# A change to a kernel

A Trainium2 kernel in raw Bass. Each change is traced through the code before it is run; then its result is given, and at the end why.

## The inputs

From the reference program:

~~~python
D_MODEL = 1024
BATCH = 1
SEQ = 1024
DEPTH = 2
N_META = 16
BLOCK = 128
WINDOW = 128
A_HEADS = 8
A_KV_HEADS = 2
A_HEAD_DIM = 64
A_WIDTH = A_HEADS * A_HEAD_DIM
B_HEADS = 8
B_NOPE_DIM = 64
B_ROPE_DIM = 32
B_V_DIM = 64
B_WIDTH = B_HEADS * B_V_DIM
Q_LORA_RANK = 256
KV_LORA_RANK = 128
MIX_WIDTH = A_WIDTH + B_WIDTH
IN_SIZES = (A_WIDTH, A_KV_HEADS * A_HEAD_DIM, A_KV_HEADS * A_HEAD_DIM, A_WIDTH,
            Q_LORA_RANK, KV_LORA_RANK, B_ROPE_DIM, B_WIDTH)
IN_WIDTH = 2 * A_WIDTH + 2 * A_KV_HEADS * A_HEAD_DIM + Q_LORA_RANK + KV_LORA_RANK + B_ROPE_DIM + B_WIDTH
N_BUCKETS = 32
MAX_DISTANCE = 128
ROPE_THETA = 10000.0
EPS = 1e-6
kernel_name = "hymba_swa_mla_hybrid_encoder"
_drawn_inputs = setup_inputs
def setup_inputs(seed: int = 0) -> dict:
    key = jax.random.key(seed)
    ks = jax.random.split(key, 16)
    f32 = jnp.float32
    nrm = lambda k, s, sc: jax.random.normal(k, s, f32) * sc
    gain = lambda k, s: 1.0 + 0.1 * jax.random.normal(k, s, f32)
    return {
        "x": nrm(ks[0], (BATCH, SEQ, D_MODEL), 1.0),
        "meta_tokens": nrm(ks[1], (N_META, D_MODEL), 1.0),
        "rel_bias_table": nrm(ks[2], (N_BUCKETS, A_HEADS), 0.5),
        "norm_in": gain(ks[3], (DEPTH, D_MODEL)),
        "w_in": nrm(ks[4], (DEPTH, D_MODEL, IN_WIDTH), D_MODEL ** -0.5),
        "sink_a": nrm(ks[5], (DEPTH, A_HEADS), 0.5),
        "norm_q_lat": gain(ks[6], (DEPTH, Q_LORA_RANK)),
        "w_uq": nrm(ks[7], (DEPTH, Q_LORA_RANK, B_HEADS * (B_NOPE_DIM + B_ROPE_DIM)), Q_LORA_RANK ** -0.5),
        "norm_kv_lat": gain(ks[8], (DEPTH, KV_LORA_RANK)),
        "w_ukv": nrm(ks[9], (DEPTH, KV_LORA_RANK, B_HEADS * (B_NOPE_DIM + B_V_DIM)), KV_LORA_RANK ** -0.5),
        "norm_out_a": gain(ks[10], (DEPTH, A_WIDTH)),
        "norm_out_b": gain(ks[11], (DEPTH, B_WIDTH)),
        "w_out": nrm(ks[12], (DEPTH, MIX_WIDTH, D_MODEL), MIX_WIDTH ** -0.5),
        "norm_final": gain(ks[13], (D_MODEL,)),
    }
def setup_inputs(seed=0):
    import zlib
    import numpy as np
    out = dict(_drawn_inputs(seed))
    spreads = {}
    factors = {'sink_a': 8.0}
    for name, (base, spread) in spreads.items():
        noise = np.random.default_rng([zlib.crc32(name.encode()), seed]).standard_normal(out[name].shape)
        drawn = base * np.exp(spread * noise) if base else spread * noise
        out[name] = __import__('jax').numpy.asarray(drawn.astype(out[name].dtype))
    for name, factor in factors.items():
        out[name] = (out[name] * factor).astype(out[name].dtype)
    return out
~~~

## The kernel

This version passes the check below. Parts that the changes do not touch are left out, as marked.

~~~python
import numpy as np
import concourse.bass as bass
from concourse import mybir
F32 = mybir.dt.float32
F32R = mybir.dt.float32r
ALU = mybir.AluOpType
ACT = mybir.ActivationFunctionType
AX = mybir.AxisListType
ds = bass.ds
P = 128
D = 1024
KD = D // P
SEQ = 1024
META = 16
L = META + SEQ
DEPTH = 2
NB = SEQ // P
TILES = NB + 1
CH = 348
NC = 3
LP = NC * CH
HEADS = 8
GROUPS = 2
GH = HEADS // GROUPS
DH = 64
ROPE = 32
NOPE = 64
QD = NOPE + ROPE
# ... lines 29 to 32 left out
START = 6
MASKED = -1e30
WTILES = 34
W_LAT, W_HEAD, W_GATE, W_OUT = 6, 10, 18, 26
WIDE = WTILES - 1 - HEADS
MLA_SCALE = float(QD) ** -0.5
COL_K, COL_V, COL_GA, COL_CQ, COL_KR, COL_GB = 512, 640, 768, 1280, 1664, 1696
STATS = 15
ROOTS = 9
# ... lines 42 to 44 left out
def tok(t):
    return (0, META) if t == 0 else (META + P * (t - 1), P)
def kcol(t):
    return 0 if t == 0 else KPAD + P * (t - 1)
def build(nc, tokens_t, rel_bias_table, sinks, gains_in, gains_latent, gains_out, gain_final, w_narrow, w_wide,
          w_heads, rotary, bucket_onehot, identity, out):
    cursor = [16512]
    def sb(name, shape, dt):
        n = int(np.prod(shape[1:])) * 4
        t = nc.alloc_sbuf_tensor_at(name, shape, dt, offset=cursor[0])
        cursor[0] += (n + 31) // 32 * 32
        assert cursor[0] <= nc.sbuf_usable_end, (name, cursor[0])
        return t
    HY = sb("residual_or_outputs", [P, KD, LP], F32)
    UH = sb("act_hi", [P, KD, LP], F32R)
    UL = sb("act_lo", [P, KD, LP], F32R)
    WR = sb("w_raw_tile", [P, KD, P], F32)
    WH = [sb(f"w_hi_{i}", [P, KD, P], F32R) for i in range(2)]
    WL = [sb(f"w_lo_{i}", [P, KD, P], F32R) for i in range(2)]
    IDR = sb("ident", [P, P], F32R)
    GIN = sb("gain_in", [P, DEPTH, KD], F32)
    GLAT = sb("gain_latents", [P, DEPTH, 3], F32)
    GOUT = sb("gain_out", [P, DEPTH, KD], F32)
    GFIN = sb("gain_final", [P, KD], F32)
    EPSC = sb("eps", [P, 1], F32)
    VA = [sb("v_ones_0", [P, TILES, P], F32)]
    MZ = sb("neg_max_cols", [P, QD + TILES], F32R)
# ... lines 72 to 79 left out
    RST = sb("rstd", [P, CH], F32)
# ... lines 81 to 86 left out
    VTW = PW[0:DH].rearrange("p s n -> p (s n)")
    NUM = sb("win_outputs", [P, 512], F32)
    DEN = sb("win_denominators", [P, 512], F32)
    QDUP = sb("win_q_hi_twice", [P, GH, LP], F32R)
    QLO = sb("win_q_lo_negmax", [DH + 1, GH, LP], F32R)
    KS = sb("win_k_hi_over_lo", [P, KPAD + SEQ], F32R)
# ... lines 93 to 99 left out
    MZW = sb("win_neg_max_cols", [P, GH, DH + 1], F32R)
    MX = sb("win_max", [P, GH], F32)
    MX2 = sb("win_max_meta", [P, GH], F32)
    TTS = sb("win_max_scratch", [P, 2, META + 3 * P], F32)
    cursor[0] = base
    LH = sb("latent_hi", [P, 3, LP], F32R)
    LL = sb("latent_lo", [P, 3, LP], F32R)
# ... lines 107 to 114 stand in the diff
    VT = sb("values_t", [P, LP], F32)
    ROT = sb("rotary_table", [P, LP], F32)
# ... lines 117 to 129 stand in the diff
    out_mem = dict(sq=[sb(f"out_squares_{i}", [P, 4, CH], F32) for i in range(NC)],
                   ss=[sb(f"out_square_sums_{i}", [P, CH], F32) for i in range(NC)])
    ps = nc.alloc_psum_tensor("banks", [P, 8, 512], F32)
    hd = nc.dram_tensor("residual_spill", (P, KD, LP), F32, kind="Internal").ap()
# ... lines 134 to 157 left out
    st_sq, st_ss, st_ms, st_rt, st_rst = (sem(n) for n in ("st_sq", "st_ss", "st_ms", "st_rt", "st_rst"))
    u_norm, u_hi, u_lo_dve, u_lo_pool = (sem(n) for n in ("u_norm", "u_hi", "u_lo_dve", "u_lo_pool"))
    n_sq, n_acc = sem("next_squares"), sem("next_sums")
    w_hi, w_split = sem("w_hi"), sem("w_split")
# ... lines 162 to 165 left out
    we_done, we_max, we_neg, we_row, we_evac = (sem(n) for n in ("we_done", "we_max", "we_neg", "we_row", "we_evac"))
    w_out, w_recip, w_norm = sem("w_out"), sem("w_recip"), sem("w_norm")
    lat_done, lat_used, lat_norm, lat_hi, lat_lo = (sem(n) for n in ("lat_done", "lat_used", "lat_norm", "lat_hi", "lat_lo"))
    mla_init = sem("mla_init")
    kr_rot, kr_add, kr_hi, kr_lo = (sem(n) for n in ("kr_rot", "kr_add", "kr_hi", "kr_lo"))
    q_done, q_used, q_add, q_hi, q_lo = (sem(n) for n in ("q_done", "q_used", "q_add", "q_hi", "q_lo"))
    k_done, k_used, k_hi = sem("k_done"), sem("k_used"), sem("k_hi")
    v_done, v_copied = sem("v_done"), sem("v_copied")
    m_est, m_max, m_row, m_evac = sem("m_est"), sem("m_max"), sem("m_row"), sem("m_evac")
# ... lines 175 to 183 left out
    FIRST_TILE = [sum(len(band(i)) for i in range(b)) for b in range(TILES + 1)]
    WS = FIRST_TILE[TILES]
    def three(pe, out_ap, ah, al, bh, bl, start=True, stop=True):
        pe.matmul(out_ap, ah, bh, start=start, stop=False)
        pe.matmul(out_ap, al, bh, start=False, stop=False)
        return pe.matmul(out_ap, ah, bl, start=False, stop=stop)
    def chunk(c):
        return slice(CH * c, CH * (c + 1))
    def key_pieces(c):
        if c == 0:
# ... lines 194 to 199 stand in the diff
        return ((0, 1), (2, 3), (), ())[i] if len(band(b)) < 4 else ((0, 1), (2,), (3,), ())[i]
    block_ctx = nc.Block()
    block = block_ctx.__enter__()
    @block.sync
    def _(sp):
# ... lines 205 to 211 left out
        for dst, src in ((GIN, gains_in), (GLAT, gains_latent), (GOUT, gains_out), (GFIN, gain_final)):
# ... lines 213 to 215 left out
        sp.nop(nofuse=True)
# ... lines 217 to 219 left out
        def weights(n, dst, src):
            sp.wait_ge(w_split, START + n)
            sp.nop(nofuse=True)
            sp.dma_start(dst, src).then_inc(dma_w, 16)
        def wide(l, idx, i):
            weights(WTILES * l + idx, WR[:], w_wide[ds(WIDE * l + i, 1)].rearrange("a p k n -> p (a k) n"))
# ... lines 226 to 228 left out
        with sp.Fori(0, DEPTH) as l:
            def load_bias(g):
# ... lines 231 to 235 left out
                for dst, start, parts, n in (
# ... lines 237 to 245 left out
                    sp.dma_start(dst, skew(g, start, parts, n)).then_inc(dma_bias, 16)
            sp.wait_ge(const_pool, START + 7)
            sp.nop(nofuse=True)
            for g in range(GROUPS):
                wide(l, 3 * g, g)
                wide(l, 3 * g + 1, 2 + 2 * g)
                if g == 0:
                    sp.wait_ge(u_norm, START + 6 * l + 6)
                    sp.nop(nofuse=True)
# ... lines 255 to 263 stand in the diff
            with sp.Fori(0, HEADS) as h:
                weights(WTILES * l + W_HEAD + h, WR[:, 0:3, :],
                        w_heads[ds(8 * l + h, 1)].rearrange("a p k n -> p (a k) n"))
# ... lines 267 to 291 left out
    def _(pool):
# ... lines 293 to 297 left out
        pool.nop(nofuse=True)
        pool.memset(VA[0][0:KM, 0, 0:DH], 0.0).then_inc(const_pool, 1)
        pool.wait_ge(const_pool, START + 4)
        pool.nop(nofuse=True)
        pool.memset(TBL[32:33, :], 1.0).then_inc(const_pool, 1)
        pool.wait_ge(const_pool, START + 5)
        pool.nop(nofuse=True)
# ... lines 305 to 307 left out
        pool.nop(nofuse=True)
        pool.memset(WR[:, :, DH:P], 0.0).then_inc(const_pool, 1)
        def split(n, slot, nk, done, count, cols=P):
# ... lines 311 to 319 left out
        pool.nop(nofuse=True)
        with pool.Fori(0, DEPTH) as l:
            def wsplit(idx, slot, nk, done, count, cols=P):
                split(WTILES * l + idx, slot, nk, done, count, cols)
# ... lines 324 to 335 left out
            for ap, v in ((BTM[0:KM], MASKED), (BM0[:], MASKED), (MZW[:].bitcast(F32), 0.0),
                          (KS[:, 0:KPAD].bitcast(F32), 0.0), (KH1[:, 0:KPAD].bitcast(F32), 0.0)):
                last = pool.memset(ap, v)
# ... lines 339 to 342 left out
            with pool.Fori(0, GROUPS) as g:
# ... lines 344 to 350 left out
                pool.tensor_copy(BM0[SINK_ROW:SINK_ROW + 1, :, :],
                                 sk.unsqueeze(2).broadcast_to([1, GH, META])).then_inc(win_rows, 1)
# ... lines 353 to 355 left out
                split(WTILES * l + 3 * g + 2, 0, KD, wq_done, q0 + 3)
                split(WTILES * l + 3 * g + 3, 0, KD, wq_done, q0 + 9)
                split(WTILES * l + 3 * g + 4, 1, KD, wq_done, q0 + 6)
# ... lines 359 to 370 stand in the diff
                latent_lo(0, c)
            wsplit(W_HEAD, 0, 3, lat_done, 12 * l + 9)
            for c in range(NC):
                latent_lo(1, c)
            pool.wait_ge(lat_lo, START + 6 * l + 6)
            pool.nop(nofuse=True)
            for i in range(2):
                pool.memset(KAH[i][QD:QD + 1, :].bitcast(F32), 1.0)
                last = pool.memset(QH[i][QD:QD + 1, L:LP].bitcast(F32), 0.0)
            last.then_inc(mla_init, 1)
            pool.wait_ge(mla_init, START + 2 * l + 2)
            pool.nop(nofuse=True)
            wsplit(W_HEAD + 1, 1, 3, lat_done, 12 * l + 12)
            with pool.Fori(0, 3) as p:
                wsplit(W_HEAD + 2 * p + 2, 0, 3, k_done, 3 * (8 * l + 2 * p + 1))
                wsplit(W_HEAD + 2 * p + 3, 1, 3, k_done, 3 * (8 * l + 2 * p + 2))
            wsplit(W_GATE, 0, KD, k_done, 3 * (8 * l + 7))
            wsplit(W_GATE + 1, 1, KD, k_done, 3 * (8 * l + 8))
            pool.wait_ge(m_norm, START + 24 * l + 24)
            pool.nop(nofuse=True)
            def denominators(j, u, half):
                for c in range(NC):
                    pool.wait_ge(st_rt, START + STATS * l + 9 + 3 * half + c + 1)
# ... lines 394 to 408 left out
            for c in range(NC):
# ... lines 410 to 412 left out
                pool.tensor_tensor(UL[:, k, chunk(c)], HY[:, k, chunk(c)], UH[:, k, chunk(c)].bitcast(F32),
                                   ALU.subtract).then_inc(z_pool, 1)
            next_gate_tile(KD - 1, 1)
            with pool.Fori(0, 3) as jp:
                for u in range(2):
                    split(WTILES * l + W_OUT + 2 + 2 * jp + u, u, KD, o_done, 24 * l + 3 * (2 * jp + u + 1))
# ... lines 419 to 426 stand in the diff
        act.wait_ge(const_pool, START + 1)
        act.wait_ge(ones_set, START + 1)
        for c in range(NC):
# ... lines 430 to 433 left out
        with act.Fori(0, DEPTH) as l:
# ... lines 435 to 445 left out
            with act.Fori(0, GROUPS) as g:
# ... lines 447 to 468 left out
                def row(b):
                    a, nq = tok(b)
# ... lines 471 to 481 left out
                for b in range(TILES):
                    nq = tok(b)[1]
                    tiles = band(b)
                    for i, t in enumerate(tiles):
                        X = 2 * WS * l + WS * g + FIRST_TILE[b] + i
# ... lines 487 to 490 left out
                        act.wait_ge(ws_biased, START + X + 1)
                        act.activation(PW[0:rows, s, 0:GH * nq], PW[0:rows, s, 0:GH * nq], ACT.Exp).then_inc(ws_exp, 1)
                        if b > 0 and i == 1:
                            finish(b - 1)
# ... lines 495 to 525 stand in the diff
                    if main:
                        X = 27 * G + s
                        rows = META if s % 9 == 0 else P
                        i = 27 * par + s
                        act.wait_ge(m_s, START + X + 1)
                        act.wait_ge(m_pv, START + X + 1 - PROB_SLOTS)
                        act.activation(P32[i % PROB_SLOTS][0:rows, :], ps[0:rows, 3 + i % 2, 0:CH], ACT.Exp,
                                       scale=MLA_SCALE).then_inc(m_exp, 1)
                    if main and s == 4:
                        max_row(G, 2, par)
                    if not prep:
# ... lines 537 to 558 stand in the diff
                act_head(8 * l + 2 * p + 2, 0, True, True)
            act_head(8 * l + 7, 1, True, False)
            def gate_exp(jp, u):
# ... lines 562 to 592 left out
            with act.Fori(0, KD // 2) as jp:
                for u in range(2):
                    for c in range(NC):
# ... lines 596 to 599 left out
                        act.activation(SQ[0][:, NC * u + c, :], y, ACT.Square).then_inc(n_sq, 1)
        for c in range(NC):
            act.wait_ge(st_rst, START + ROOTS * DEPTH + c)
            roots(STATS * DEPTH + c, D, RT[:])
    @block.vector
    def _(dve):
# ... lines 606 to 612 stand in the diff
            dve.wait_ge(st_rst, START + mr + 1)
            dve.nop(nofuse=True)
        dve.wait_ge(dma_const, 16 * 5)
        dve.tensor_scalar(NSINK[:], SINKS[:], -1.0, None, ALU.mult).then_inc(const_dve, 1)
# ... lines 617 to 620 left out
        def gain(t, l, k):
            return t[:, ds(l, 1), ds(k, 1)].rearrange("p a k -> p (a k)")
        for c in range(NC):
            sums(c, c, c, norm_mem, KD)
        with dve.Fori(0, DEPTH) as l:
# ... lines 626 to 629 left out
            for c in range(NC):
# ... lines 631 to 637 left out
                for k in range(KD):
                    last = dve.scalar_tensor_tensor(U32[c % 2][:, k, :], HY[:, k, chunk(c)], gain(GIN, l, k), RST[:], ALU.mult, ALU.mult)
# ... lines 640 to 642 left out
            with dve.Fori(0, GROUPS) as g:
# ... lines 644 to 690 left out
                def finish(b):
# ... lines 692 to 697 left out
                    for e in blocks:
                        a, nq = tok(e)
                        r0 = DH * (e % 2)
                        for hh in range(2):
                            def part(t):
                                return t[r0:r0 + DH, 0:w].rearrange("p (i h q) -> p i h q", i=2, h=2)[:, :, hh, :]
                            last = dve.tensor_tensor(HY[DH * hh:DH * hh + DH, ds(2 * g, 2), a:a + nq], part(NUM), part(DEN), ALU.mult)
                        last.then_inc(w_norm, 1)
                for b in range(TILES):
                    w = GH * tok(b)[1]
                    tiles = band(b)
                    for i, t in enumerate(tiles):
                        X = 2 * WS * l + WS * g + FIRST_TILE[b] + i
# ... lines 711 to 721 left out
                        dve.tensor_tensor(PW[0:rows, s % 4, 0:w].rearrange("p (h q) -> p h q", h=GH),
                                          ps[0:rows, 3 + s % 2, 0:w].rearrange("p (h q) -> p h q", h=GH), bias, ALU.add).then_inc(ws_biased, 1)
                        for hh in est_heads(b, i):
                            maximum(b + 1, hh)
                        if est_heads(b, i) and est_heads(b, i)[-1] == GH - 1:
                            negate(b + 1)
                        if i == 2 and b % 2 == 1:
                            if b == 1:
# ... lines 730 to 770 stand in the diff
                dve.wait_ge(m_pv, START + 27 * G + 9 * c + 9)
                dve.wait_ge(m_norm, START + C)
                dve.reciprocal(T2[0:DH, :], ps[DH:P, bank, 0:CH]).then_inc(m_recip, 1)
# ... lines 774 to 777 left out
                dve.tensor_tensor(y, ps[0:DH, bank, 0:CH], T2[0:DH, :], ALU.mult).then_inc(m_norm, 1)
            def dve_head(G, par, main, prep, pair, pair_before):
                n = 1 - par
# ... lines 781 to 815 stand in the diff
                dve_head(8 * l + 2 * p + 2, 0, True, True, 5 + p, 4 + p)
            dve_head(8 * l + 7, 1, True, False, 7, 7)
            normalise(8 * l + 7, 1, 2, 7)
# ... lines 819 to 891 left out
    def _(pe):
        def mean_square(m, slot, mem):
            pe.wait_ge(st_ss, START + m + 1)
            pe.wait_ge(st_rt, START + m)
            pe.matmul(ps[:, 7, 0:CH], ONES[:], mem["ss"][slot][:], start=True, stop=True).then_inc(st_ms, 1)
# ... lines 897 to 903 left out
        def project(slot, c, m_cols, nk=KD, src=(UH, UL), k0=0, w_k0=0, bank0=0, last_k_ready=None):
            o = ps[0:m_cols, bank0 + c, 0:CH]
            for k in range(nk):
                if k == nk - 1 and last_k_ready is not None:
                    pe.wait_ge(z_last, START + last_k_ready)
                mm = three(pe, o, WH[slot][:, w_k0 + k, 0:m_cols], WL[slot][:, w_k0 + k, 0:m_cols],
                           src[0][:, k0 + k, chunk(c)], src[1][:, k0 + k, chunk(c)], start=(k == 0), stop=(k == nk - 1))
            return mm
        with pe.Fori(0, DEPTH) as l:
# ... lines 913 to 916 left out
            with pe.Fori(0, GROUPS) as g:
# ... lines 918 to 975 left out
                for x, (b, i) in enumerate(STEPS):
                    a, nq = tok(b)
# ... lines 978 to 983 left out
                    bank = ps[0:r, 3 + x % 2, 0:w].rearrange("p (h q) -> p h q", h=GH)
# ... lines 985 to 992 left out
                    if len(band(b)) == 2 and i == 1:
                        rows(b + 1)
                values(WS - 2)
# ... lines 996 to 1013 stand in the diff
                    c, t = s // 9, s % 9
                    r = META if t == 0 else P
                    bank = 5 + (3 * par + c) % 2
                    if t == 0:
                        pe.wait_ge(m_norm, START + 3 * G + c - 1)
                    pe.wait_ge(m_exp, START + 27 * G + s + 1)
                    pe.matmul(ps[:, bank, 0:CH], VA[par][0:r, t, :], P32[(27 * par + s) % PROB_SLOTS][0:r, :],
                              start=(t == 0), stop=(t == 8)).then_inc(m_pv, 1)
                return values
            def pe_head(h, par, main, prep, values_before):
                G = 8 * l + h
# ... lines 1025 to 1040 stand in the diff
                        c, t = s // 9, s % 9
                        a, r = tok(t)
                        if s == 0:
                            pe.wait_ge(q_lo, START + 3 * G + 3)
                            pe.wait_ge(k_used, START + 3 * G + 3)
                            pe.wait_ge(v_copied, START + 2 * G + 2)
                        if t == 0:
                            pe.wait_ge(m_evac, START + 3 * G + c + 1)
                        buf = (27 * par + s) % 2
                        pe.wait_ge(m_exp, START + X - 1)
                        o = ps[0:r, 3 + buf, 0:CH]
                        pe.matmul(o, KAH[par][:, a:a + r], QH[par][:, chunk(c)], start=True, stop=False)
# ... lines 1053 to 1108 stand in the diff
                pe_head(2 * p + 2, 0, True, True, values_of)
            last_values = pe_head(7, 1, True, False, values_of_head(6, 0))
            for s in range(27 - LAG, 27):
                last_values(s)
            def gate(jp, u):
                pe.wait_ge(w_split, START + WTILES * l + W_GATE + 2 * jp + u + 1)
# ... lines 1115 to 1159 left out
    wide = [keys_values, w_in[:, :, 0:512], w_in[:, :, COL_CQ:COL_CQ + 384], w_in[:, :, COL_GA:COL_GA + 512],
            w_in[:, :, COL_GB:COL_GB + 512], w_out]
# ... lines 1162 to 1210 left out
~~~

## The check

Each version is built for the chip and then run in the instruction-level simulator with its race detector on. The run must end, and the outputs must be finite and agree with the reference within bounds. A version can fail by a data race, a semaphore race, a deadlock, NaN or inf, wrong values, a read of memory that it has not written, or a refusal by the build. The simulator fills memory that was never written with NaN and refuses most reads of bytes that still belong to an earlier tile.

## Change 1, to the kernel above

~~~diff
--- before.py
+++ after.py
@@ -107,8 +107,10 @@
     KAH = [sb(f"k_hi_{i}", [QD + 1, LP], F32R) for i in range(2)]
     KAL = [sb(f"k_lo_{i}", [QD, LP], F32R) for i in range(2)]
     q_base = cursor[0]
-    QH = [sb(f"q_hi_{i}", [QD + 1, LP], F32R) for i in range(2)]
-    QL = [sb(f"q_lo_{i}", [QD, LP], F32R) for i in range(2)]
+    QH, QL = [], []
+    for i in range(2):
+        QH.append(sb(f"q_hi_{i}", [QD + 1, LP], F32R))
+        QL.append(sb(f"q_lo_{i}", [QD, LP], F32R))
     p_base = cursor[0]
     P32 = [sb(f"probs_{i}", [P, CH], F32) for i in range(PROB_SLOTS)]
     VA.append(sb("v_ones_1", [P, TILES, P], F32))
@@ -117,13 +119,13 @@
     T1 = sb("rotated", [QD, CH], F32)
     T2 = sb("recip_and_rotated", [QD, CH], F32)
     cursor[0] = q_base
+    LSS = [sb(f"lat_square_sums_{i}", [P, CH], F32) for i in range(NC)]
     LAT = sb("latents", [P, 3, LP], F32)
-    LRT = sb("lat_root", [P, CH], F32)
-    LRST = sb("lat_rstd", [P, CH], F32)
     assert cursor[0] <= p_base
     cursor[0] = p_base
-    lat_mem = dict(sq=[sb(f"latent_squares_{i}", [P, 2, CH], F32) for i in range(NC)],
-                   ss=[VT[:, CH * c:CH * (c + 1)] for c in range(NC)], rt=LRT, rst=LRST)
+    LSQ = [sb(f"latent_squares_{i}", [P, 2, CH], F32) for i in range(2)]
+    lat_mem = dict(sq=LSQ, ss=LSS, rt=sb("lat_root", [P, CH], F32), rst=sb("lat_rstd", [P, CH], F32))
+    LRST = lat_mem["rst"]
     cursor[0] = base
     GE = [sb(f"gate_{i}", [P, CH], F32) for i in range(2 * NC)]
     ROOTY = sb("root_outputs", [P, 2, LP], F32)
@@ -194,6 +196,7 @@
             return [(0, META, 0), (META, CH - META, KPAD)]
         n = min(CH, L - CH * c)
         return [(0, n, CH * c - META + KPAD)]
+    LATENT = ((slice(0, 1), slice(2, 3)), (slice(1, 3), slice(0, 2)))
     def est_heads(b, i):
         if b == NB:
             return ()
@@ -255,9 +258,10 @@
                     sp.dma_start(hd[:, :, :], HY[:]).then_inc(dma_spill, 16)
                 wide(l, 3 * g + 2, 3 + 2 * g)
                 load_bias(g)
-            for i in range(3):
-                wide(l, W_LAT + i, 6 + i)
-            weights(WTILES * l + W_LAT + 3, WR[:, :, 0:2 * ROPE], w_narrow[ds(l, 1)].rearrange("a p k n -> p (a k) n"))
+            wide(l, W_LAT, 8)
+            weights(WTILES * l + W_LAT + 1, WR[:, :, 0:2 * ROPE], w_narrow[ds(l, 1)].rearrange("a p k n -> p (a k) n"))
+            wide(l, W_LAT + 2, 6)
+            wide(l, W_LAT + 3, 7)
             sp.wait_ge(w_norm, START + 18 * l + 18)
             sp.nop(nofuse=True)
             sp.dma_start(ROT[:], rotary[:, :]).then_inc(dma_rot, 16)
@@ -359,12 +363,12 @@
             pool.wait_ge(w_norm, START + 18 * l + 18)
             pool.nop(nofuse=True)
             wsplit(W_LAT + 2, 0, KD, lat_done, 12 * l + 3)
-            wsplit(W_LAT + 3, 1, KD, lat_done, 12 * l + 6, 2 * ROPE)
+            wsplit(W_LAT + 3, 1, KD, lat_done, 12 * l + 6)
             def latent_lo(i, c):
-                k = slice(0, 2) if i == 0 else slice(2, 3)
+                src, dst = LATENT[i]
                 pool.wait_ge(lat_hi, START + 6 * l + 3 * i + c + 1)
                 pool.nop(nofuse=True)
-                pool.tensor_tensor(LL[:, k, chunk(c)], LAT[:, k, chunk(c)], LH[:, k, chunk(c)].bitcast(F32),
+                pool.tensor_tensor(LL[:, dst, chunk(c)], LAT[:, src, chunk(c)], LH[:, dst, chunk(c)].bitcast(F32),
                                    ALU.subtract).then_inc(lat_lo, 1)
             pool.memset(VA[1][:, :, DH:P], 1.0).then_inc(mla_init, 1)
             for c in range(NC):
@@ -419,8 +423,9 @@
     @block.scalar
     def _(act):
         def squares(m, slot, src, mem, n):
-            act.wait_ge(st_ss, START + m - NC + 1)
-            act.activation(mem["sq"][slot][:, 0:n, :], src, ACT.Square).then_inc(st_sq, 1)
+            slots = len(mem["sq"])
+            act.wait_ge(st_ss, START + m - slots + 1)
+            act.activation(mem["sq"][slot % slots][:, 0:n, :], src, ACT.Square).then_inc(st_sq, 1)
         def roots(m, width, out_ap):
             act.wait_ge(st_ms, START + m + 1)
             act.activation(out_ap, ps[:, 7, 0:CH], ACT.Sqrt, bias=EPSC[:], scale=1.0 / width).then_inc(st_rt, 1)
@@ -495,31 +500,65 @@
                     if len(tiles) == 2:
                         row(b + 1)
                 finish(NB)
-            def latent_hi(i, c):
-                k = slice(0, 2) if i == 0 else slice(2, 3)
-                act.wait_ge(lat_norm, START + 6 * l + 3 * i + c + 1)
-                act.activation(LH[:, k, chunk(c)], LAT[:, k, chunk(c)], ACT.Copy).then_inc(lat_hi, 1)
-            m = STATS * l + 3
-            for c in range(NC):
-                act.wait_ge(lat_used, START + 9 * l + 3 + c + 1)
-                squares(m + c, c, LAT[:, 0:2, chunk(c)], lat_mem, 2)
-            for c in range(NC):
-                act.wait_ge(st_rst, START + ROOTS * l + 3 + c)
-                roots(m + c, 256, LRT[:])
-                act.wait_ge(lat_used, START + 9 * l + 6 + c + 1)
-                squares(m + 3 + c, c, LAT[:, 2:3, chunk(c)], lat_mem, 1)
-                latent_hi(0, c)
-            for c in range(NC):
-                act.wait_ge(st_rst, START + ROOTS * l + 6 + c)
-                roots(m + 3 + c, 128, LRT[:])
-                act.wait_ge(kr_add, START + 3 * l + c + 1)
-                act.activation(KAH[0][NOPE:QD, chunk(c)], T1[NOPE:QD, :], ACT.Copy)
-                act.activation(KAH[1][NOPE:QD, chunk(c)], T1[NOPE:QD, :], ACT.Copy).then_inc(kr_hi, 1)
-                latent_hi(1, c)
             def max_row(G, r, slot):
                 a, n = ((0, 400), (400, 384), (784, 256))[r]
                 act.wait_ge(m_row, START + 3 * G + r + 1)
                 act.activation(QH[slot][QD:QD + 1, a:a + n], ps[QD:QD + 1, 7, 0:n], ACT.Copy).then_inc(m_evac, 1)
+            def latent_out(i, tile, c):
+                act.wait_ge(lat_done, START + 12 * l + 3 * tile + c + 1)
+                act.activation(LAT[:, i, chunk(c)], ps[:, c, 0:CH], ACT.Copy).then_inc(lat_used, 1)
+            def latent_squares(i, c):
+                act.wait_ge(lat_used, START + 9 * l + 6 * i + c + 1)
+                squares(STATS * l + 3 + 3 * i + c, c, LAT[:, LATENT[i][0], chunk(c)], lat_mem, i + 1)
+            def latent_roots(i, c):
+                act.wait_ge(st_rst, START + ROOTS * l + 3 + 3 * i + c)
+                roots(STATS * l + 3 + 3 * i + c, (128, 256)[i], lat_mem["rt"][:])
+            def latent_hi(i, c):
+                act.wait_ge(lat_norm, START + 6 * l + 3 * i + c + 1)
+                act.activation(LH[:, LATENT[i][1], chunk(c)], LAT[:, LATENT[i][0], chunk(c)], ACT.Copy).then_inc(lat_hi, 1)
+            def q_hi_part(G, slot, c):
+                act.wait_ge(q_add, START + 3 * G + c + 1)
+                act.activation(QH[slot][0:QD, chunk(c)], T1[:], ACT.Copy).then_inc(q_hi, 1)
+            def k_hi_part(G, slot, c):
+                act.wait_ge(k_done, START + 3 * G + c + 1)
+                act.activation(KAH[slot][0:NOPE, chunk(c)], ps[0:NOPE, c, 0:CH], ACT.Copy)
+                act.activation(VT[0:DH, chunk(c)], ps[NOPE:P, c, 0:CH], ACT.Copy).then_inc(k_hi, 1)
+            def v_out(G, slot, meta):
+                act.wait_ge(v_done, START + 2 * G + 1 + meta)
+                if meta:
+                    act.activation(VA[slot][0:META, 0, 0:DH], ps[0:META, 7, 0:DH], ACT.Copy).then_inc(v_copied, 1)
+                else:
+                    act.activation(VA[slot][:, 1:9, 0:DH], ps[:, 7, :].rearrange("p (t d) -> p t d", d=DH), ACT.Copy).then_inc(v_copied, 1)
+            act.wait_ge(w_norm, START + 18 * l + 18)
+            for c in range(NC):
+                latent_out(0, 0, c)
+                latent_squares(0, c)
+            for c in range(NC):
+                latent_roots(0, c)
+                act.wait_ge(kr_add, START + 3 * l + c + 1)
+                act.activation(KAH[0][NOPE:QD, chunk(c)], T1[NOPE:QD, :], ACT.Copy)
+                act.activation(KAH[1][NOPE:QD, chunk(c)], T1[NOPE:QD, :], ACT.Copy).then_inc(kr_hi, 1)
+                latent_hi(0, c)
+            for c in range(NC):
+                latent_out(1, 2, c)
+            for c in range(NC):
+                latent_out(2, 3, c)
+                latent_squares(1, c)
+            latent_roots(1, 0)
+            latent_hi(1, 0)
+            for c in range(NC):
+                k_hi_part(8 * l, 0, c)
+            latent_roots(1, 1)
+            latent_hi(1, 1)
+            latent_roots(1, 2)
+            q_hi_part(8 * l, 0, 0)
+            latent_hi(1, 2)
+            v_out(8 * l, 0, False)
+            q_hi_part(8 * l, 0, 1)
+            v_out(8 * l, 0, True)
+            q_hi_part(8 * l, 0, 2)
+            max_row(8 * l, 0, 0)
+            max_row(8 * l, 1, 0)
             def act_head(G, par, main, prep):
                 n = 1 - par
                 for s in range(27):
@@ -537,22 +576,16 @@
                         continue
                     if s in (1, 3, 5):
                         c = s // 2
-                        act.wait_ge(q_add, START + 3 * (G + 1) + c + 1)
-                        act.activation(QH[n][0:QD, chunk(c)], T1[:], ACT.Copy).then_inc(q_hi, 1)
+                        q_hi_part(G + 1, n, c)
                     if s in (4, 6, 8):
                         c = s // 2 - 2
-                        act.wait_ge(k_done, START + 3 * (G + 1) + c + 1)
-                        act.activation(KAH[n][0:NOPE, chunk(c)], ps[0:NOPE, c, 0:CH], ACT.Copy)
-                        act.activation(VT[0:DH, chunk(c)], ps[NOPE:P, c, 0:CH], ACT.Copy).then_inc(k_hi, 1)
+                        k_hi_part(G + 1, n, c)
                     if s == 10:
-                        act.wait_ge(v_done, START + 2 * (G + 1) + 1)
-                        act.activation(VA[n][:, 1:9, 0:DH], ps[:, 7, :].rearrange("p (t d) -> p t d", d=DH), ACT.Copy).then_inc(v_copied, 1)
+                        v_out(G + 1, n, False)
                     if s == 13:
-                        act.wait_ge(v_done, START + 2 * (G + 1) + 2)
-                        act.activation(VA[n][0:META, 0, 0:DH], ps[0:META, 7, 0:DH], ACT.Copy).then_inc(v_copied, 1)
+                        v_out(G + 1, n, True)
                     if s in (21, 26):
                         max_row(G + 1, 0 if s == 21 else 1, n)
-            act_head(8 * l - 1, 1, False, True)
             act_head(8 * l, 0, True, True)
             with act.Fori(0, 3) as p:
                 act_head(8 * l + 2 * p + 1, 1, True, True)
@@ -606,7 +639,7 @@
         def sums(m, mq, slot, mem, n):
             dve.wait_ge(st_sq, START + mq + 1)
             dve.wait_ge(st_ms, START + m - NC + 1)
-            dve.tensor_reduce(mem["ss"][slot][:], mem["sq"][slot][:, 0:n, :].rearrange("p k n -> p n k"), AX.X, ALU.add).then_inc(st_ss, 1)
+            dve.tensor_reduce(mem["ss"][slot][:], mem["sq"][slot % len(mem["sq"])][:, 0:n, :].rearrange("p k n -> p n k"), AX.X, ALU.add).then_inc(st_ss, 1)
         def rstd(m, mr, mem):
             dve.wait_ge(st_rt, START + m + 1)
             dve.reciprocal(mem["rst"][:], mem["rt"][:]).then_inc(st_rst, 1)
@@ -730,41 +763,67 @@
                                 dve.wait_ge(dma_spill, 16 * (l + 1))
                             finish(b - 1)
                 finish(NB)
-            def latent_out(i, c):
-                dve.wait_ge(lat_done, START + 12 * l + 3 * i + c + 1)
-                dve.tensor_copy(LAT[:, i, chunk(c)], ps[:, c, 0:CH]).then_inc(lat_used, 1)
+            def latent_sums(i, c):
+                sums(STATS * l + 3 + 3 * i + c, 12 * l + 3 + 3 * i + c, c, lat_mem, i + 1)
             def latent_norm(i, c):
                 dve.wait_ge(lat_norm, START + 6 * l + 3 * i + c)
                 rstd(STATS * l + 3 + 3 * i + c, ROOTS * l + 3 + 3 * i + c, lat_mem)
-                for k in ((0, 1), (2,))[i]:
-                    last = dve.scalar_tensor_tensor(LAT[:, k, chunk(c)], LAT[:, k, chunk(c)], gain(GLAT, l, k), LRST[:],
+                for row, k in (((0, 2),), ((1, 0), (2, 1)))[i]:
+                    last = dve.scalar_tensor_tensor(LAT[:, row, chunk(c)], LAT[:, row, chunk(c)], gain(GLAT, l, k), LRST[:],
                                                     ALU.mult, ALU.mult)
                 last.then_inc(lat_norm, 1)
-            m, mq = STATS * l + 3, 12 * l + 3
-            for i in range(2):
-                for c in range(NC):
-                    latent_out(i, c)
-                    if i == 1 and c > 0:
-                        sums(m + c - 1, mq + c - 1, c - 1, lat_mem, 2)
-            sums(m + 2, mq + 2, 2, lat_mem, 2)
-            for c in range(NC):
-                latent_out(2, c)
-                latent_norm(0, c)
-                sums(m + 3 + c, mq + 3 + c, c, lat_mem, 1)
+            def rotate_q(G, c, bank):
+                dve.wait_ge(q_done, START + 3 * G + c + 1)
+                dve.wait_ge(q_lo, START + 3 * G + c)
+                dve.tensor_tensor(T1[:], ps[0:QD, bank, 0:CH], ROT[0:QD, chunk(c)], ALU.mult)
+                dve.tensor_tensor(T2[NOPE:QD, :], ps[QD:P, bank, 0:CH], ROT[QD:P, chunk(c)], ALU.mult).then_inc(q_used, 1)
+                dve.wait_ge(q_used, START + 3 * G + c + 1)
+                dve.tensor_tensor(T1[NOPE:QD, :], T1[NOPE:QD, :], T2[NOPE:QD, :], ALU.add).then_inc(q_add, 1)
+            def q_lo_part(G, slot, c):
+                dve.wait_ge(q_hi, START + 3 * G + c + 1)
+                dve.tensor_tensor(QL[slot][0:QD, chunk(c)], T1[:], QH[slot][0:QD, chunk(c)].bitcast(F32), ALU.subtract).then_inc(q_lo, 1)
+            def k_lo_part(G, slot, c):
+                dve.wait_ge(k_hi, START + 3 * G + c + 1)
+                dve.tensor_tensor(KAL[slot][0:NOPE, chunk(c)], ps[0:NOPE, c, 0:CH],
+                                  KAH[slot][0:NOPE, chunk(c)].bitcast(F32), ALU.subtract).then_inc(k_used, 1)
+            def estimated_max(G, j):
+                nq = tok(j)[1]
+                dve.wait_ge(m_est, START + 9 * G + j + 1)
+                if j == 0:
+                    dve.wait_ge(m_row, START + 3 * G)
+                dve.tensor_reduce(MZ[0:nq, QD + j:QD + j + 1], ps[0:nq, 0:3, 0:CH], AX.XY, ALU.max, negate=True).then_inc(m_max, 1)
+            for c in range(NC):
+                latent_sums(0, c)
             dve.wait_ge(dma_rot, 16 * (l + 1))
             for c in range(NC):
-                dve.wait_ge(lat_done, START + 12 * l + 9 + c + 1)
+                dve.wait_ge(lat_done, START + 12 * l + 3 + c + 1)
                 dve.wait_ge(kr_lo, START + 3 * l + c)
                 dve.tensor_tensor(T1[NOPE:QD, :], ps[0:ROPE, c, 0:CH], ROT[NOPE:QD, chunk(c)], ALU.mult)
                 dve.tensor_tensor(T2[NOPE:QD, :], ps[ROPE:2 * ROPE, c, 0:CH], ROT[QD:P, chunk(c)], ALU.mult).then_inc(kr_rot, 1)
                 dve.wait_ge(kr_rot, START + 3 * l + c + 1)
                 dve.tensor_tensor(T1[NOPE:QD, :], T1[NOPE:QD, :], T2[NOPE:QD, :], ALU.add).then_inc(kr_add, 1)
-                latent_norm(1, c)
+                latent_norm(0, c)
                 dve.wait_ge(kr_hi, START + 3 * l + c + 1)
                 for i in range(2):
                     last = dve.tensor_tensor(KAL[i][NOPE:QD, chunk(c)], T1[NOPE:QD, :], KAH[0][NOPE:QD, chunk(c)].bitcast(F32), ALU.subtract)
                 last.then_inc(kr_lo, 1)
             dve.wait_ge(kr_lo, START + 3 * l + 3)
+            latent_sums(1, 0)
+            latent_sums(1, 1)
+            latent_norm(1, 0)
+            latent_sums(1, 2)
+            latent_norm(1, 1)
+            for c in range(NC):
+                k_lo_part(8 * l, 0, c)
+            rotate_q(8 * l, 0, 3)
+            latent_norm(1, 2)
+            q_lo_part(8 * l, 0, 0)
+            for c in range(NC):
+                if c > 0:
+                    rotate_q(8 * l, c, 3 + c)
+                    q_lo_part(8 * l, 0, c)
+                for j in range(3 * c, 3 * c + 3):
+                    estimated_max(8 * l, j)
             def normalise(G, par, c, pair):
                 C = 3 * G + c
                 bank = 5 + (3 * par + c) % 2
@@ -781,35 +840,19 @@
                 for s in range(27):
                     if prep and s in (0, 2, 4):
                         c = s // 2
-                        dve.wait_ge(q_done, START + 3 * (G + 1) + c + 1)
-                        dve.wait_ge(q_lo, START + 3 * (G + 1) + c)
-                        dve.tensor_tensor(T1[:], ps[0:QD, c, 0:CH], ROT[0:QD, chunk(c)], ALU.mult)
-                        dve.tensor_tensor(T2[NOPE:QD, :], ps[QD:P, c, 0:CH], ROT[QD:P, chunk(c)], ALU.mult).then_inc(q_used, 1)
-                        dve.wait_ge(q_used, START + 3 * (G + 1) + c + 1)
-                        dve.tensor_tensor(T1[NOPE:QD, :], T1[NOPE:QD, :], T2[NOPE:QD, :], ALU.add).then_inc(q_add, 1)
+                        rotate_q(G + 1, c, c)
                     if prep and s in (1, 3, 5):
                         c = s // 2
-                        dve.wait_ge(q_hi, START + 3 * (G + 1) + c + 1)
-                        dve.tensor_tensor(QL[n][0:QD, chunk(c)], T1[:], QH[n][0:QD, chunk(c)].bitcast(F32), ALU.subtract).then_inc(q_lo, 1)
+                        q_lo_part(G + 1, n, c)
                     if prep and s in (4, 6, 8):
                         c = s // 2 - 2
-                        dve.wait_ge(k_hi, START + 3 * (G + 1) + c + 1)
-                        dve.tensor_tensor(KAL[n][0:NOPE, chunk(c)], ps[0:NOPE, c, 0:CH],
-                                          KAH[n][0:NOPE, chunk(c)].bitcast(F32), ALU.subtract).then_inc(k_used, 1)
+                        k_lo_part(G + 1, n, c)
                     if prep and s >= 10 and s % 2 == 0:
-                        j = s // 2 - 5
-                        nq = tok(j)[1]
-                        dve.wait_ge(m_est, START + 9 * (G + 1) + j + 1)
-                        if j == 0:
-                            dve.wait_ge(m_row, START + 3 * (G + 1))
-                        dve.tensor_reduce(MZ[0:nq, QD + j:QD + j + 1], ps[0:nq, 0:3, 0:CH], AX.XY, ALU.max,
-                                          negate=True).then_inc(m_max, 1)
+                        estimated_max(G + 1, s // 2 - 5)
                     if main and s == 3 and pair_before is not None:
                         normalise(G - 1, n, 2, pair_before)
                     if main and s in (13, 22):
                         normalise(G, par, s // 9 - 1, pair)
-            dve.wait_ge(lat_lo, START + 6 * l + 6)
-            dve_head(8 * l - 1, 1, False, True, None, None)
             dve_head(8 * l, 0, True, True, 4, None)
             with dve.Fori(0, 3) as p:
                 dve_head(8 * l + 2 * p + 1, 1, True, True, 4 + p, 4 + p)
@@ -996,18 +1039,80 @@
                 values(WS - 1)
             for i in range(4):
                 pe.wait_ge(w_split, START + WTILES * l + W_LAT + i + 1)
-                if i == 2:
-                    pe.wait_ge(we_evac, START + 18 * l + 18)
                 for c in range(NC):
                     if i == 0:
                         pe.wait_ge(we_max, START + 4 * (18 * l + 18))
+                    elif i == 2:
+                        pe.wait_ge(kr_rot, START + 3 * l + c + 1)
                     else:
-                        pe.wait_ge(lat_used, START + 9 * l + 3 * (i - 1) + c + 1)
-                    project(i % 2, c, P if i < 3 else 2 * ROPE).then_inc(lat_done, 1)
-                    if i >= 2:
-                        mean_square(STATS * l + 3 * (i - 1) + c, c, lat_mem)
+                        pe.wait_ge(lat_used, START + 9 * l + (0, 0, 0, 3)[i] + c + 1)
+                    project(i % 2, c, 2 * ROPE if i == 1 else P).then_inc(lat_done, 1)
+                    if i == 1:
+                        if c == 0:
+                            pe.wait_ge(we_evac, START + 18 * l + 18)
+                        mean_square(STATS * l + 3 + c, c, lat_mem)
+                    if i == 3 and c > 0:
+                        mean_square(STATS * l + 6 + c - 1, c - 1, lat_mem)
+            def q_product(N, slot, c, bank0):
+                project(slot, c, P, 2, (LH, LL), 0, 0, bank0=bank0).then_inc(q_done, 1)
+            def kv_product(N, slot, c):
+                three(pe, ps[:, c, 0:CH], WH[slot][:, 2, :], WL[slot][:, 2, :], LH[:, 2, chunk(c)], LL[:, 2, chunk(c)]).then_inc(k_done, 1)
+            def transpose_v(N, meta):
+                if meta:
+                    pe.wait_ge(v_copied, START + 2 * N + 1)
+                    pe.nop(nofuse=True)
+                else:
+                    pe.wait_ge(m_evac, START + 3 * N)
+                    pe.wait_ge(k_hi, START + 3 * N + 3)
+                for t in (0,) if meta else range(1, TILES):
+                    a, r = tok(t)
+                    o = ps[0:r, 7, DH * (t - 1):DH * t] if t else ps[0:META, 7, 0:DH]
+                    mm = pe.matmul(o, VT[0:DH, a:a + r], IDR[0:DH, 0:DH].bitcast(F32), start=True, stop=True)
+                mm.then_inc(v_done, 1)
+            def estimated_scores(N, slot, j):
+                a, r = tok(j)
+                pe.wait_ge(m_max, START + 9 * N + j)
+                for c, k0 in enumerate((0, CH, L - CH)):
+                    mm = pe.matmul(ps[0:r, c, 0:CH], QH[slot][0:QD, a:a + r], KAH[slot][0:QD, k0:k0 + CH], start=True, stop=True)
+                mm.then_inc(m_est, 1)
+            def max_rows(N, r, slot):
+                tiles = ((0, 1, 2, 3), (4, 5, 6), (7, 8))[r]
+                pe.wait_ge(m_max, START + 9 * N + tiles[-1] + 1)
+                pe.wait_ge(m_evac, START + 3 * N + r)
+                o = 0
+                for j in tiles:
+                    nq = tok(j)[1]
+                    mm = pe.matmul(ps[0:QD + 1, 7, o:o + nq], MZ[0:nq, j:j + QD + 1], IDR[0:nq, 0:nq], start=True, stop=True)
+                    o += nq
+                mm.then_inc(m_row, 1)
+            N = 8 * l
+            pe.wait_ge(w_split, START + WTILES * l + W_HEAD + 1)
             pe.wait_ge(lat_lo, START + 6 * l + 3)
-            pe.wait_ge(kr_rot, START + 3 * l + 3)
+            for c in range(NC):
+                pe.wait_ge(lat_used, START + 9 * l + 6 + c + 1)
+                kv_product(N, 0, c)
+            mean_square(STATS * l + 8, 2, lat_mem)
+            pe.wait_ge(lat_lo, START + 6 * l + 4)
+            q_product(N, 0, 0, 3)
+            pe.wait_ge(st_rt, START + STATS * l + 9)
+            transpose_v(N, False)
+            pe.wait_ge(lat_lo, START + 6 * l + 5)
+            q_product(N, 0, 1, 3)
+            transpose_v(N, True)
+            pe.wait_ge(k_used, START + 3 * N + 3)
+            pe.wait_ge(kr_lo, START + 3 * l + 3)
+            for c in range(NC):
+                pe.wait_ge(q_hi, START + 3 * N + c + 1)
+                for j in range(3 * c, 3 * c + 3):
+                    estimated_scores(N, 0, j)
+                    if j == 2:
+                        pe.wait_ge(lat_lo, START + 6 * l + 6)
+                        q_product(N, 0, 2, 3)
+                if c == 1:
+                    pe.wait_ge(v_copied, START + 2 * N + 2)
+                    max_rows(N, 0, 0)
+            max_rows(N, 1, 0)
+            pe.wait_ge(mla_init, START + 2 * l + 2)
             def values_of_head(h, par):
                 G = 8 * l + h
                 def values(s):
@@ -1025,16 +1130,6 @@
                 values = values_of_head(h, par)
                 n = 1 - par
                 N = G + 1
-                def mrow(H, r, slot):
-                    tiles = ((0, 1, 2, 3), (4, 5, 6), (7, 8))[r]
-                    pe.wait_ge(m_max, START + 9 * H + tiles[-1] + 1)
-                    pe.wait_ge(m_evac, START + 3 * H + r)
-                    o = 0
-                    for j in tiles:
-                        nq = tok(j)[1]
-                        mm = pe.matmul(ps[0:QD + 1, 7, o:o + nq], MZ[0:nq, j:j + QD + 1], IDR[0:nq, 0:nq], start=True, stop=True)
-                        o += nq
-                    mm.then_inc(m_row, 1)
                 for s in range(27):
                     if main:
                         X = 27 * G + s
@@ -1053,56 +1148,35 @@
                         pe.matmul(o, KAL[par][:, a:a + r], QH[par][0:QD, chunk(c)], start=False, stop=False)
                         pe.matmul(o, KAH[par][0:QD, a:a + r], QL[par][:, chunk(c)], start=False, stop=True).then_inc(m_s, 1)
                     if main and s == 3:
-                        mrow(G, 2, par)
+                        max_rows(G, 2, par)
                     if prep:
                         if s == 0:
                             pe.wait_ge(w_split, START + WTILES * l + W_HEAD + h + 2)
                         if s in (0, 2, 4):
                             c = s // 2
                             pe.wait_ge(m_max, START + 9 * N)
-                            project(n, c, P, 2, (LH, LL), 0, 0).then_inc(q_done, 1)
+                            q_product(N, n, c, 0)
                         if s in (3, 5, 7):
                             c = (s - 3) // 2
                             pe.wait_ge(q_used, START + 3 * N + c + 1)
-                            if s == 3 and not main:
-                                pe.wait_ge(lat_lo, START + 6 * l + 6)
-                            o = ps[:, c, 0:CH]
-                            three(pe, o, WH[n][:, 2, :], WL[n][:, 2, :], LH[:, 2, chunk(c)], LL[:, 2, chunk(c)]).then_inc(k_done, 1)
+                            kv_product(N, n, c)
                         if s in (9, 12):
-                            if s == 9:
-                                pe.wait_ge(m_evac, START + 3 * N)
-                                pe.wait_ge(k_hi, START + 3 * N + 3)
-                            else:
-                                pe.wait_ge(v_copied, START + 2 * N + 1)
-                                pe.nop(nofuse=True)
-                            for t in range(1, TILES) if s == 9 else (0,):
-                                a, r = tok(t)
-                                o = ps[0:r, 7, DH * (t - 1):DH * t] if t else ps[0:META, 7, 0:DH]
-                                mm = pe.matmul(o, VT[0:DH, a:a + r], IDR[0:DH, 0:DH].bitcast(F32), start=True, stop=True)
-                            mm.then_inc(v_done, 1)
+                            transpose_v(N, s == 12)
                         if s >= 10 and s % 2 == 0:
                             j = s // 2 - 5
-                            a, r = tok(j)
                             if j == 0:
                                 pe.wait_ge(k_used, START + 3 * N + 3)
-                                if not main:
-                                    pe.wait_ge(kr_lo, START + 3 * l + 3)
-                                    pe.wait_ge(mla_init, START + 2 * l + 2)
-                            pe.wait_ge(m_max, START + 9 * N + j)
-                            for c, k0 in enumerate((0, CH, L - CH)):
-                                mm = pe.matmul(ps[0:r, c, 0:CH], QH[n][0:QD, a:a + r], KAH[n][0:QD, k0:k0 + CH], start=True, stop=True)
-                            mm.then_inc(m_est, 1)
+                            estimated_scores(N, n, j)
                         if s == 20:
                             pe.wait_ge(v_copied, START + 2 * N + 2)
-                            mrow(N, 0, n)
+                            max_rows(N, 0, n)
                         if s == 26:
-                            mrow(N, 1, n)
+                            max_rows(N, 1, n)
                     if main and s >= LAG:
                         values(s - LAG)
                     elif main and values_before is not None:
                         values_before(27 + s - LAG)
                 return values
-            pe_head(-1, 1, False, True, None)
             values_of = pe_head(0, 0, True, True, None)
             with pe.Fori(0, 3) as p:
                 values_of = pe_head(2 * p + 1, 1, True, True, values_of_head(2 * p, 0))
~~~

### Trace

1. The hunks in order.
 - Allocation: QH and QL are interleaved; LSS (3) and LAT sit at q_base; LSQ (2), root and rstd sit at p_base. VT no longer holds sums.
 - LATENT maps LAT rows to LH/LL rows.
 - sp: tile order is now index 8, narrow, 6, 7.
 - pool: W_LAT+3 is split at full width; `latent_lo` uses LATENT.
 - act: squares take a slot modulo; latent evacuation moves to ACT; head 0 preparation is written out.
 - dve: latent sums, norms, rotation, low parts and maxima are reordered; its `lat_lo` wait is removed.
 - pe: the kr projection comes second; head 0 does its k product first and its q products in banks 3 to 5; `pe_head(-1, ...)` is gone.

2. Space. One [*, CH] tile is 1392 bytes, padded to 1408. LP*4 = 4176, padded to 4192. LSS 3*1408 = 4224, LAT 12528 padded to 12544, sum 16768. QH/QL 4*4192 = 16768. `assert cursor[0] <= p_base` holds with equality. At p_base: 2*2784 + 2*1408 = 8384, against 8352 for the old squares. PROB_SLOTS is not printed. The early `pool.memset(VA[1]...)` would meet these buffers only if P32 ended below 8384. P32 comes in multiples of 1408, so clearing 8352 (six slots, 8448) also clears 8384. How many slots there are stays unseen.

3. Aliases. LSS covers 0..4208 and QH[0] covers 0..4176. LAT row 0 is 4224..8400 and QL[0] is 4192..8368. Rows 1 and 2 lie under QH[1] and QL[1]. Can `q_hi_part(8l, 0, 0)` hit LSS before PE reads it? ACT first runs `latent_roots(1, 2)`, which waits for st_ms of m = 15l+8, the last reader of LSS. Can `q_lo_part` hit LAT row 0 while pool reads it? DVE waited `q_done`, and PE waited `lat_lo` 6l+4 before that product, past all three row 0 reads. Of DVE's own writes, the removed DVE wait on 6l+6 matters only for QL[1]; head 1's q_done follows PE's wait on 6l+6. Pool's memset of QH[0] row 96, bytes 4160..4176, waits lat_lo 6l+6, which follows ACT's last root.

4. Squares in two slots. Slots are 0,1,0 for m = 3,4,5 and 0,1,0 for m = 6,7,8. For m = 6 the wait is st_ss START+5, which covers sums 3 and 4 but not 5, also slot 0. Is slot 0 overwritten early? ACT already passed `latent_roots(0, 2)`, whose matmul m = 5 waited st_ss START+6. That orders it. m = 8 waits START+7, which is sum 6, the right one.

5. First latent phase at l = 0. PE projects tile 0 into banks 0..2. ACT evacuates after w_norm 18, lat_used 1..3. PE tile 1 at c waits lat_used c+1, then does `mean_square(3+c)`. That waits st_rt 3+c, given by the ACT roots of c-1. ACT at c needs kr_add c+1, whose projection is issued before that matmul. DVE's `latent_norm(0, c)` needs st_rt, which ACT gives before waiting kr_add. No cycle appears. Tile 2 at c waits kr_rot c+1, after both reads of bank c. The narrow tile is split at full width inside the group loop; columns 64..127 hold earlier weights, and PE reads only 0:2*ROPE.

6. Second phase. PE i=3, c=2 issues lat_done 12, then ms(7), which waits st_rt 7. ACT evacuates c=2, squares m=8 (st_ss 7, sum 6), then `latent_roots(1, 0)` with st_ms 7 from ms(6). This proceeds. `mean_square(8)` needs sum 8, which DVE issues after `latent_norm(1, 0)`, and st_rt 8, which ACT gives after three k_hi parts whose products precede it. This proceeds too. Bank 7 is rewritten by `transpose_v` only after st_rt 9.

7. Estimates. j=0..2 use columns 0..272, inside chunk 0; j=3..5 end at 656, below 696; j=6..8 wait q_hi 3. DVE's maxima for c=0 wait m_est 1..3, and PE issues those after q_hi 1 without needing `rotate_q` of c=1. `max_rows(N, 1, 0)` waits m_evac 1, which ACT gives after q_hi 3. The order closes. Banks 0..2 are overwritten after k_used 3.

8. Weight slots, first loads. W_HEAD goes to slot 0 after lat_done 9, when tile 2 is finished. W_HEAD+1 goes to slot 1 after lat_done 12. Next is `wsplit(W_HEAD + 2 * p + 2, 0, 3, k_done, 3 * (8 * l + 2 * p + 1))`: at l=0, p=0 it rewrites WH[0] and WL[0] k 0..2 once k_done reaches 3 past START. What does k_done 3 prove now? In the old order q products ran at s = 0, 2, 4 and the last k product at s = 7, so the third k_done came after every q read of the slot.

9. Now PE issues three `kv_product(N, 0, c)` first, giving k_done 3, and only then `q_product(N, 0, 0, 3)`, `q_product(N, 0, 1, 3)` and, after estimates 0..2, `q_product(N, 0, 2, 3)`. Each reads `WH[slot][:, w_k0 + k, 0:m_cols]` and WL for k = 0, 1 of slot 0. The count is met while all three reads are outstanding.

10. Does another wait hold pool back? Before that split pool passes lat_lo 6, mla_init 2 and lat_done 12, then needs the W_HEAD+2 tile from sp. sp's `weights` waits only `w_split` START+n. The third q product waits the same lat_lo 6 that pool has just passed, and beforehand PE needs q_hi 1 and m_max 1 and 2. No printed line makes pool wait on q_done, q_used or anything after the third q product. The body of `split` is not printed, but its arguments carry only `k_done` and the count.

11. Later heads keep q before k, so the fault lies at head 0 of each layer (p=0). Slot 1's first reuse waits k_done 6, reached in `pe_head(0, ...)` after head 1's q products.

12. Forecast: the latent chain and aliases are ordered, with no deadlock found. The write of head 2's weights into slot 0 against head 0's remaining q reads is ordered by nothing. It should be reported as a data race; wrong q values could follow on an unlucky schedule, but the unordered access is met first.

Verdict before the run: it fails with a data race (chance of passing: 6 in 100).

### Result

The version failed with a data race.

~~~text
RaceCondition: Single-core race (core 0)
WRITE(w_hi_0_53) without proper synchronization with prior op READ(w_hi_0_53) which is PE instruction #1201, but this WRITE is only synchronized with PE instructions through #1174.
Prior Instruction I-6347 :  PE Matmult out=[dt.float32@banks_set+2560:[[4096, 128], [1, 348]]] in=[dt.float32r@latent_lo_99_set+696:[[3132, 128], [1, 348]], dt.float32r@w_hi_0_53_set:[[1024, 128], [1, 128]]] start_tensor_calc=False stop_tensor_calc=False tile_size=(128, 128) tile_position=(0, 0) 
Current Instruction I-890 :  PL TensorCopy out=[dt.float32r@w_hi_0_53_set:[[1024, 128], [1, 384]]] in=[dt.float32@w_raw_tile_52_set:[[1024, 128], [1, 384]]]  update:S[w_hi]++1
~~~

## Trying a fix

Steps 8 to 10 found it. PE #1201 reads `w_hi_0` in chunk 2's q product: bank 5, 2560/512. Pool's I-890 writes that slot. Limit #1174 likely ends q product 0, reached through `latent_norm(1, 2)`; products 1 and 2 stay uncovered.

~~~diff
--- before.py
+++ after.py
@@ -387,4 +387,6 @@
             wsplit(W_HEAD + 1, 1, 3, lat_done, 12 * l + 12)
             with pool.Fori(0, 3) as p:
+                pool.wait_ge(q_done, START + 3 * (8 * l + 2 * p + 1))
+                pool.nop(nofuse=True)
                 wsplit(W_HEAD + 2 * p + 2, 0, 3, k_done, 3 * (8 * l + 2 * p + 1))
                 wsplit(W_HEAD + 2 * p + 3, 1, 3, k_done, 3 * (8 * l + 2 * p + 2))
~~~

At p=0 the added wait needs all three q products of head 0; at later p `k_done` still covers the k reads that follow q. None of head 0's preparation needs the W_HEAD+2 tile, so no cycle arises, and past START PE alone raises `q_done`, in order. Space is unchanged. The remaining risk is a fault the first one hid, such as an alias resting on the unprinted PROB_SLOTS. Chance of passing: 87 in 100.

The patched version passed the check.

The run confirms that the patched order passes the check; the patched version was not run on a chip. The patch cures the fault: at p=0 the split waits for the third q product, and at later p the wait asks for nothing that `k_done` does not already imply. It gives up only the unsafe overlap at head 0. Only issuing the q products before the last k product on PE would deadlock: the second waits `lat_lo` 6l+5, which rests on `latent_hi(1, 1)`, and ACT reaches that only after three `k_hi_part` calls that need all three k products. ACT and DVE would have to be reordered too, which takes back part of the change.

## Why change 1 failed

The deciding rule comes from the code and from the Trainium skill's architecture page: engines run in parallel and are ordered only by semaphores, so the count that frees a weight slot has to imply its last read. In the kernel before the change the q products ran at s = 0, 2, 4 and the last k product at s = 7, so the third `k_done` implied every q read of the slot. A chip is exposed too: head 2's weights could replace head 0's during its product (not run).

The trace in hindsight. The forecast was right, by the right cause; steps 8 to 10 decided it. Step 10 goes too far in one clause: no printed line of pool waits on `q_done` directly, but its `lat_hi` 6 wait in `latent_lo(1, 2)` implies `q_done` 1 through ACT and DVE. So the first q product is ordered before the write, and the second and third are exposed; "all three" in step 9 is true of the `k_done` count alone. Step 10's open point, the unprinted body of `split`, is settled by the message: nothing there orders the write after the reported read. Step 2 left PROB_SLOTS unseen; the patched version leaves the allocation untouched and passed, so neither that layout nor the chain of steps 3 to 7 holds a fault that the check reports. No run showed wrong q values.

To carry over. When products that read one weight slot are reordered, find each wait that frees the slot and check that its count, alone or with the waits before it, still implies the last read, in the peeled first head as well as in the loop.
